# A change to a kernel

A Trainium2 kernel in Tile for eight cores. Each change is traced through the code before it is run; then its result is given, and at the end why.

## The inputs

From the reference program:

~~~python
D_MODEL = 1024
BATCH = 1
SEQ = 256
DEPTH = 2
CHUNK = 64
EPS = 1e-6
PLE_DIM = 256
D_FF = 2816
FFN_RES = 0.5
N_EVEN = (DEPTH + 1) // 2
N_ODD = DEPTH // 2
GLA_HEADS = 4
GLA_V = D_MODEL // 2
GLA_DV = GLA_V // GLA_HEADS
GLA_QK = GLA_V // 2
GLA_DK = GLA_QK // GLA_HEADS
GLA_RANK = 16
GLA_GATE_TEMP = 16.0
LRU_WIDTH = D_MODEL // 2
LRU_BLOCKS = 8
LRU_BW = LRU_WIDTH // LRU_BLOCKS
CONV_W = 4
LRU_C = 8.0
MIX0_SPLITS = [int(c) for c in np.cumsum([GLA_QK, GLA_QK, GLA_V, GLA_V, GLA_RANK, LRU_WIDTH])]
MIX0_COLS = 2 * GLA_QK + 2 * GLA_V + GLA_RANK + 2 * LRU_WIDTH
MIX0_OUT = GLA_V + LRU_WIDTH
HG_DK = 128
HG_HEADS = D_MODEL // HG_DK
HG_DV = 128
HG_K = HG_HEADS * HG_DK
HG_V = HG_HEADS * HG_DV
MIX1_SPLITS = [HG_K, 2 * HG_K, 2 * HG_K + HG_V]
MIX1_COLS = 2 * HG_K + 2 * HG_V
kernel_name = 'hybrid_gla_rglru_hgrn2_macaron_ple'
~~~

The reference program's inputs, by name, type and shape, before any split over the cores:

~~~text
x: bfloat16 [1, 256, 1024]
p: bfloat16 [2, 1, 256, 256]
ffn_norm: bfloat16 [2, 2, 1024]
ffn_w1: bfloat16 [2, 2, 1024, 2816]
ffn_w3: bfloat16 [2, 2, 1024, 2816]
ffn_w2: bfloat16 [2, 2, 2816, 1024]
mix_norm: bfloat16 [2, 1024]
ple_norm: bfloat16 [2, 1024]
ple_proj: bfloat16 [2, 256, 1024]
ple_gate: bfloat16 [2, 1024, 1024]
final_norm: bfloat16 [1024]
m0_w_in: bfloat16 [1, 1024, 2576]
gla_gate_up: bfloat16 [1, 16, 256]
gla_gate_bias: bfloat16 [1, 256]
gla_head_norm: bfloat16 [1, 128]
lru_conv_w: bfloat16 [1, 4, 512]
lru_conv_b: bfloat16 [1, 512]
lru_wa: bfloat16 [1, 8, 64, 64]
lru_ba: bfloat16 [1, 512]
lru_wx: bfloat16 [1, 8, 64, 64]
lru_bx: bfloat16 [1, 512]
lru_lambda: bfloat16 [1, 512]
m0_w_out: bfloat16 [1, 1024, 1024]
m1_w_in: bfloat16 [1, 1024, 4096]
hgrn_lb_logits: bfloat16 [2, 1024]
hgrn_head_norm: bfloat16 [1, 128]
m1_w_out: bfloat16 [1, 1024, 1024]
~~~

## The kernel

This version passes the check below. Lines that stand in the diff are not repeated here, as marked.

~~~python
from concourse import mybir
import concourse.bass as bass
BF = mybir.dt.bfloat16
F32 = mybir.dt.float32
I32 = mybir.dt.int32
AF = mybir.ActivationFunctionType
OP = mybir.AluOpType
ALL = ("core_a", "core_b", "hbm")
# ... lines 9 to 14 stand in the diff
        "ffn_norm": (None, None, ALL),
        "ffn_w1": (None, None, None, ALL),
        "ffn_w3": (None, None, None, ALL),
        "ffn_w2": (None, None, ALL, None),
        "mix_norm": (None, ALL),
        "ple_norm": (None, ALL),
        "ple_proj": (None, None, ALL),
        "ple_gate": (None, None, ALL),
        "final_norm": (ALL,),
        "gla_gate_up": (None, None, ("core_a", "core_b")),
        "gla_gate_bias": (None, ("core_a", "core_b")),
        "gla_head_norm": (None, "hbm"),
        "lru_conv_w": (None, None, ALL),
        "lru_conv_b": (None, ALL),
        "lru_wa": (None, ALL, None, None),
        "lru_ba": (None, ALL),
        "lru_wx": (None, ALL, None, None),
        "lru_bx": (None, ALL),
        "lru_lambda": (None, ALL),
        "hgrn_lb_logits": (None, ALL),
        "m1_w_out": (None, ALL, None),
    }
def kernel(tc, ins, outs):
    nc = tc.nc
    with (
        tc.sbuf_pool(name="wp", bufs=1) as wp,
        tc.sbuf_pool(name="sb", bufs=2) as sb,
        tc.psum_pool(name="pp", bufs=1) as pp,
    ):
        Kernel(tc, nc, ins, outs, wp, sb, pp).run()
class Kernel:
    def __init__(self, tc, nc, ins, outs, wp, sb, pp):
        self.tc, self.nc, self.ins, self.outs = tc, nc, ins, outs
        self.wp, self.sb, self.pp = wp, sb, pp
    def bank(self, tag, bufs):
        return self.pp.tile([128, 512], F32, tag=tag, bufs=bufs, name=tag)
    def u(self):
        return self.bank("u", 3)
    def o(self):
        return self.bank("o", 2)
    def consts(self):
        nc, wp = self.nc, self.wp
        self.idf = wp.tile([128, 128], F32, name="idf")
        nc.gpsimd.memset(self.idf[:], 0.0)
        nc.gpsimd.affine_select(out=self.idf[:], in_=self.idf[:], compare_op=OP.not_equal, fill=1.0,
                                base=0, pattern=[[-1, 128]], channel_multiplier=1)
        self.idb = wp.tile([128, 128], BF, name="idb")
        nc.vector.tensor_copy(self.idb[:], self.idf[:])
        self.idh = wp.tile([128, 128], BF, name="idh")
        nc.vector.tensor_scalar_mul(self.idh[:], self.idf[:], 0.5)
        self.ones_b = wp.tile([128, 8], BF, name="ones_b")
# ... lines 66 to 71 stand in the diff
        nc, wp = self.nc, self.wp
        self.xl = wp.tile([128, 2, 128], BF, name="xl")
        nc.sync.dma_start(out=self.xl[:], in_=self.ins["x"][0].rearrange("(h p) d -> p h d", p=128))
        vr = wp.tile([40, 128], BF, name="vr")
        nc.vector.memset(vr[:], 0.0)
        i = self.ins
        q = nc.scalar
        q.dma_start(out=vr[0:4, :], in_=i["ffn_norm"][:, :, :].rearrange("a b d -> (a b) d"))
        q.dma_start(out=vr[4:6, :], in_=i["mix_norm"][:, :])
        q.dma_start(out=vr[6:8, :], in_=i["ple_norm"][:, :])
        q.dma_start(out=vr[8:9, :], in_=i["final_norm"][:].unsqueeze(0))
        q.dma_start(out=vr[9:11, :], in_=i["hgrn_lb_logits"][:, :])
        q.dma_start(out=vr[11:12, :], in_=i["hgrn_head_norm"][:, :])
        q.dma_start(out=vr[12:13, 0:64], in_=i["gla_head_norm"][:, :])
        q.dma_start(out=vr[13:17, 64:128], in_=i["lru_conv_w"][0])
        q.dma_start(out=vr[17:18, 64:128], in_=i["lru_conv_b"][:, :])
        q.dma_start(out=vr[18:19, 64:128], in_=i["lru_ba"][:, :])
        q.dma_start(out=vr[19:20, 64:128], in_=i["lru_bx"][:, :])
        q.dma_start(out=vr[20:21, 64:128], in_=i["lru_lambda"][:, :])
        self.vr = vr
    def vecs(self):
        nc, wp = self.nc, self.wp
        ps = self.o()
        nc.tensor.matmul(ps[:, 0:40], self.vr[:, :], self.idb[0:40, 0:40], start=True, stop=True)
        self.vc = wp.tile([128, 40], F32, name="vc")
        nc.vector.tensor_copy(self.vc[:], ps[:, 0:40])
        self.cols = dict(
            ffn=lambda l, s: self.vc[:, 2 * l + s:2 * l + s + 1],
            mix=lambda l: self.vc[:, 4 + l:5 + l],
# ... lines 101 to 124 stand in the diff
        pT = self.wp.tile([128, 2, 256], BF, name=f"pT{l}")
        ps = self.o()
        for k in range(2):
            for h in range(2):
                nc.tensor.matmul(ps[:, k * 256 + h * 128:k * 256 + h * 128 + 128],
                                 pl[:, h, k * 128:(k + 1) * 128], self.idb[:], start=True, stop=True)
        nc.vector.tensor_copy(pT[:].rearrange("p a b -> p (a b)"), ps[:])
        ps2 = self.o()
        for k in range(2):
            nc.tensor.matmul(ps2[:, 0:256], wj[:, k], pT[:, k], start=k == 0, stop=k == 1)
        pp_ = self.wp.tile([128, 256], F32, name=f"pp{l}")
        nc.vector.tensor_scalar_mul(pp_[:], ps2[:, 0:256], 0.5)
        return pp_
    def load_m1(self):
        nc, wp, ins = self.nc, self.wp, self.ins
        pid = self.pid
# ... lines 141 to 152 stand in the diff
        pid = self.pid
        head = pid >> 1
        half = pid & 1
        w = ins["m0_w_in"][0].rearrange("(k p) f -> p k f", p=128)
# ... lines 157 to 181 stand in the diff
        lT = wp.tile([16, 8, 128], BF, name="lT")
        for a in range(2):
            ps = self.o()
            for k in range(4):
                nc.tensor.matmul(ps[0:16, k * 128:(k + 1) * 128], m["wl"][:, a * 4 + k], self.idb[:], start=True, stop=True)
            nc.vector.tensor_copy(lT[:, a * 4:a * 4 + 4].rearrange("p a b -> p (a b)"), ps[0:16, :])
        ps = self.o()
        for k in range(8):
            nc.tensor.matmul(ps[:, k * 64:(k + 1) * 64], lT[:, k], m["up"][:], start=True, stop=True)
        nc.vector.tensor_copy(m["wt"][:, :, 192:256], ps[:].rearrange("p (k f) -> p k f", k=8))
        sm = wp.tile([128, 128], F32, name="sm")
        nc.vector.memset(sm[:], 1.0)
        nc.gpsimd.affine_select(out=sm[:], in_=sm[:], compare_op=OP.is_gt, fill=0.0, base=0,
                                pattern=[[-1, 128]], channel_multiplier=1)
        ind = wp.tile([128, 2], BF, name="ind")
        nc.vector.memset(ind[:], 0.0)
        nc.vector.memset(ind[0:64, 0:1], 1.0)
        nc.vector.memset(ind[64:128, 1:2], 1.0)
        m["ind"] = ind
        nc.vector.memset(sm[64:128, 0:64], 0.0)
        smb = wp.tile([128, 128], BF, name="smb")
        nc.vector.tensor_copy(smb[:], sm[:])
        m["sm"] = smb
        R = slice(64, 128)
        vc = self.vc
        lw = wp.tile([128, 4, 3, 128], BF, name="lw")
        nc.vector.memset(lw[R], 0.0)
        for j in range(4):
            cw = vc[R, 13 + j:14 + j]
            nc.vector.tensor_scalar_mul(lw[R, j, 0, 64:128], m["wa"][R, 0], cw)
            nc.vector.tensor_scalar_mul(lw[R, j, 1, 64:128], m["wa"][R, 1], cw)
            nc.vector.tensor_scalar_mul(lw[R, j, 2, 64:128], self.idf[R, 64:128], cw)
        m["lw"] = lw
        wz = wp.tile([128, 2, 128], BF, name="wz")
        nc.vector.memset(wz[R], 0.0)
        nc.vector.tensor_copy(wz[R, :, 64:128], m["wa"][R])
        cbb = wp.tile([128, 1], BF, name="cbb")
        nc.vector.tensor_copy(cbb[R], vc[R, 17:18])
        ps = self.o()
        nc.tensor.matmul(ps[:, 0:1], wz[R, 0], cbb[R], start=True, stop=True)
        nc.tensor.matmul(ps[:, 1:2], wz[R, 1], cbb[R], start=True, stop=True)
        bz = wp.tile([128, 2], F32, name="bz")
        nc.vector.tensor_add(bz[R], ps[R, 0:2], vc[R, 18:20])
        m["bz"] = bz
        t = wp.tile([128, 4], F32, name="lamt")
        lam = vc[R, 20:21]
        nc.vector.scalar_tensor_tensor(t[R, 0:1], lam, -1.0, lam, OP.mult, OP.min)
        nc.scalar.activation(t[R, 1:2], t[R, 0:1], AF.Exp)
        nc.scalar.activation(t[R, 1:2], t[R, 1:2], AF.Ln, bias=1.0)
# ... lines 231 to 237 stand in the diff
        S = wp.tile([64, 128], F32, name="S0")
        nc.vector.memset(S[:], 0.0)
        m["S"] = S
        cb = wp.tile([128, 3 + 256], BF, name="cbuf")
        nc.vector.memset(cb[R, 0:3], 0.0)
        m["cbuf"] = cb
        m["h"] = wp.tile([128, 256], F32, name="hs")
        m["hc"] = 0.0
    def prep_m1(self):
        nc, wp = self.nc, self.wp
        t = wp.tile([128, 4], F32, name="lbt")
        nc.vector.tensor_sub(t[:, 0:1], self.vc[:, 10:11], self.vc[:, 9:10])
        nc.scalar.activation(t[:, 1:2], t[:, 0:1], AF.Tanh, scale=0.5)
        nc.vector.tensor_scalar(t[:, 2:3], t[:, 1:2], 0.25, 0.75, OP.mult, OP.add)
        nc.vector.tensor_scalar(t[:, 3:4], t[:, 1:2], -0.25, 0.25, OP.mult, OP.add)
# ... lines 253 to 258 stand in the diff
        pay = sb.tile([128, H], BF, tag=f"pay{h}", name="pay")
# ... lines 260 to 293 stand in the diff
        ps = self.stb[h][:, 384:512]
        nc.tensor.matmul(ps[:, 0:H], rcol[:].to_broadcast([128, 128]), self.idf[:], start=True, stop=True, skip_group_check=True)
# ... lines 296 to 356 stand in the diff
        ops = []
        for b in range(2):
            ps = self.o()
            for dt in range(4):
# ... lines 361 to 442 stand in the diff
            for j in range(4):
                nc.tensor.matmul(pg[:, n * H:(n + 1) * H], lw[HI, j, n], cb[HI, h * H + j:h * H + j + H],
                                 start=j == 0, stop=j == 3)
# ... lines 446 to 475 stand in the diff
            nc.tensor.matmul(psf[:, 0:H], wf[:, k, 0:128], xg[:, k], start=k == 0, stop=k == 7)
# ... lines 477 to 487 stand in the diff
        nc.vector.tensor_scalar(f[:], f[:], m["c2"], m["c1"], OP.mult, OP.add)
# ... lines 489 to 495 stand in the diff
        nc.vector.tensor_mul(kd[:].rearrange("p (c t) -> p c t", c=2), kk[:].rearrange("p (c t) -> p c t", c=2), D[:, :, 1:65])
        vs = T("vs", [128, 128], BF)
        nc.scalar.activation(vs[:], psv[:, 0:128], AF.Copy, scale=rcol[:])
        qg = T("qg", [128, 2, H], F32)
        nc.vector.tensor_mul(qg[:], psq[:, 0:2 * H].rearrange("p (a b) -> p a b", a=2),
                             rb[:].unsqueeze(1).to_broadcast([128, 2, H]))
        q = T("qb", [128, H], BF)
# ... lines 503 to 535 stand in the diff
        sq = sb.tile([128, H], BF, tag=f"sq{h}", name="sq")
# ... lines 537 to 602 stand in the diff
~~~

## The check

Each version is built for the chip and then run in the instruction-level simulator with its race detector on. The run must end, and the outputs must be finite and agree with the reference within bounds. A version can fail by a data race, a semaphore race, a deadlock, NaN or inf, wrong values, a read of memory that it has not written, or a refusal by the build. The simulator fills memory that was never written with NaN and refuses most reads of bytes that still belong to an earlier tile. Tile gives a tile its slot at its first write; tiles of one tag take their slots in the order in which the code first writes them, while other ready work may be reordered; a deadlock over slots is found when the kernel is built. The race detector takes semaphore waits and drains, with what follows from them, as order. Queue order serves between TensorE's matmuls and transposes, except in the row-tile case below; on another engine it does not order a compute instruction's write after an earlier compute instruction's read, whatever the distance. It also counts as data races, when nothing orders them, two engines on one PSUM bank and 32-partition quadrant, reads included; two matmuls from different row tiles of one tiling mode into one bank and quadrant; and two Pool instructions in which different Q7 cores both read or both write the same 16 partitions, the cores being counted from each operand's start partition. A wait on an engine's compute instruction covers its earlier compute instructions. Most reads of SBUF or PSUM bytes last written under another tensor's name are refused, padding included.

## Change 1, to the kernel above

~~~diff
--- before.py
+++ after.py
@@ -9,6 +9,7 @@
 G = [list(range(8))]
 EPS = 1e-6
 H = 128
+MM = 58
 def input_shard_spec():
     return {
         "x": (None, None, ALL),
@@ -66,6 +67,8 @@
         nc.vector.memset(self.ones_b[:], 1.0)
         self.ones_f = wp.tile([128, 8], F32, name="ones_f")
         nc.vector.memset(self.ones_f[:], 1.0)
+        self.nhalf = wp.tile([128, 1], F32, name="nhalf")
+        nc.vector.memset(self.nhalf[:], -0.5)
         self.zeros = wp.tile([128, 64], F32, name="zeros")
         nc.vector.memset(self.zeros[:], 0.0)
     def load_x(self):
@@ -101,24 +104,39 @@
             ple=lambda l: self.vc[:, 6 + l:7 + l],
             fin=self.vc[:, 8:9],
         )
+    def piece(self, us, out, in_):
+        self.pieces.append((us, out, in_))
+    def feed(self, us, dep=None):
+        while self.pieces and us > 0.25:
+            cost, out, in_ = self.pieces.pop(0)
+            d = self.nc.sync.dma_start(out=out, in_=in_)
+            if dep is not None:
+                self.tc.add_manual_dep(d.ins, dep.ins.name,
+                                       mybir.DependencyInfo(mybir.DependencyClass.Sync, mybir.DependencyReason.DATA),
+                                       reason="pace weight loads")
+            us -= cost
     def load_ffn(self, l, s):
-        nc, wp, ins = self.nc, self.wp, self.ins
+        wp, ins = self.wp, self.ins
         w1 = wp.tile([128, 8, 352], BF, name=f"w1_{l}{s}")
         w3 = wp.tile([128, 8, 352], BF, name=f"w3_{l}{s}")
         w2 = wp.tile([128, 3, 1024], BF, name=f"w2_{l}{s}")
-        nc.sync.dma_start(out=w1[:], in_=ins["ffn_w1"][l, s].rearrange("(k p) f -> p k f", p=128))
-        nc.sync.dma_start(out=w3[:], in_=ins["ffn_w3"][l, s].rearrange("(k p) f -> p k f", p=128))
-        nc.sync.dma_start(out=w2[:, 0:2], in_=ins["ffn_w2"][l, s, 0:256].rearrange("(k p) f -> p k f", p=128))
-        nc.sync.dma_start(out=w2[0:96, 2], in_=ins["ffn_w2"][l, s, 256:352])
+        s1 = ins["ffn_w1"][l, s].rearrange("(k p) f -> p k f", p=128)
+        s3 = ins["ffn_w3"][l, s].rearrange("(k p) f -> p k f", p=128)
+        for k in (0, 4):
+            self.piece(1.09, w1[:, k:k + 4], s1[:, k:k + 4])
+            self.piece(1.09, w3[:, k:k + 4], s3[:, k:k + 4])
+        for k in range(2):
+            self.piece(0.79, w2[:, k], ins["ffn_w2"][l, s, k * 128:(k + 1) * 128])
+        self.piece(0.6, w2[0:96, 2], ins["ffn_w2"][l, s, 256:352])
         return w1, w3, w2
     def load_ple(self, l):
-        nc, wp, ins = self.nc, self.wp, self.ins
+        wp, ins = self.wp, self.ins
         wg = wp.tile([128, 8, 128], BF, name=f"wg{l}")
-        nc.sync.dma_start(out=wg[:], in_=ins["ple_gate"][l].rearrange("(k p) f -> p k f", p=128))
+        self.piece(1.46, wg[:], ins["ple_gate"][l].rearrange("(k p) f -> p k f", p=128))
         wj = wp.tile([128, 2, 128], BF, name=f"wj{l}")
-        nc.sync.dma_start(out=wj[:], in_=ins["ple_proj"][l].rearrange("(k p) f -> p k f", p=128))
+        self.piece(0.36, wj[:], ins["ple_proj"][l].rearrange("(k p) f -> p k f", p=128))
         pl = wp.tile([128, 2, 256], BF, name=f"pl{l}")
-        nc.sync.dma_start(out=pl[:], in_=ins["p"][l, 0].rearrange("(h p) d -> p h d", p=128))
+        self.piece(0.36, pl[:], ins["p"][l, 0].rearrange("(h p) d -> p h d", p=128))
         return wg, wj, pl
     def prep_ple(self, l, wj, pl):
         nc = self.nc
@@ -141,12 +159,12 @@
         w = ins["m1_w_in"][0].rearrange("(k p) f -> p k f", p=128)
         wt = wp.tile([128, 8, 256], BF, name="m1wt")
         wf = wp.tile([128, 8, 384], BF, name="m1wf")
-        nc.sync.dma_start(out=wt[:, :, 0:128], in_=w[:, :, bass.ds(pid * 128 + 2048, 128)])
-        nc.sync.dma_start(out=wf[:, :, 0:128], in_=w[:, :, bass.ds(pid * 128 + 1024, 128)])
-        nc.sync.dma_start(out=wf[:, :, 128:256], in_=w[:, :, bass.ds(pid * 128, 128)])
-        nc.sync.dma_start(out=wf[:, :, 256:384], in_=w[:, :, bass.ds(pid * 128 + 3072, 128)])
+        self.piece(1.46, wt[:, :, 0:128], w[:, :, bass.ds(pid * 128 + 2048, 128)])
+        self.piece(1.46, wf[:, :, 0:128], w[:, :, bass.ds(pid * 128 + 1024, 128)])
+        self.piece(1.46, wf[:, :, 128:256], w[:, :, bass.ds(pid * 128, 128)])
+        self.piece(1.46, wf[:, :, 256:384], w[:, :, bass.ds(pid * 128 + 3072, 128)])
         wo = wp.tile([128, 1024], BF, name="m1wo")
-        nc.sync.dma_start(out=wo[:], in_=ins["m1_w_out"][0])
+        self.piece(1.46, wo[:], ins["m1_w_out"][0])
         return wt, wf, wo
     def load_m0(self):
         nc, wp, ins = self.nc, self.wp, self.ins
@@ -157,25 +175,24 @@
         wt = wp.tile([128, 8, 256], BF, name="m0wt")
         wf = wp.tile([128, 8, 256], BF, name="m0wf")
         wl = wp.tile([128, 8, 16], BF, name="m0wl")
-        d = nc.sync.dma_start
-        d(out=wl[:], in_=w[:, :, 1536:1552])
-        d(out=wt[:, :, 0:64], in_=w[:, :, bass.ds(pid * 64 + 512, 64)])
-        d(out=wt[:, :, 64:128], in_=w[:, :, bass.ds(head * 128 + (1 - half) * 64 + 512, 64)])
-        d(out=wt[:, :, 128:192], in_=w[:, :, bass.ds(head * 64 + 256, 64)])
-        d(out=wf[:, :, 0:64], in_=w[:, :, bass.ds(pid * 64 + 1024, 64)])
-        d(out=wf[:, :, 64:128], in_=w[:, :, bass.ds(pid * 64 + 2064, 64)])
-        d(out=wf[:, :, 128:192], in_=w[:, :, bass.ds(head * 64, 64)])
-        d(out=wf[:, :, 192:256], in_=w[:, :, bass.ds(pid * 64 + 1552, 64)])
+        self.piece(0.73, wl[:], w[:, :, 1536:1552])
+        self.piece(0.73, wt[:, :, 0:64], w[:, :, bass.ds(pid * 64 + 512, 64)])
+        self.piece(0.73, wt[:, :, 64:128], w[:, :, bass.ds(head * 128 + (1 - half) * 64 + 512, 64)])
+        self.piece(0.73, wt[:, :, 128:192], w[:, :, bass.ds(head * 64 + 256, 64)])
+        self.piece(0.73, wf[:, :, 0:64], w[:, :, bass.ds(pid * 64 + 1024, 64)])
+        self.piece(0.73, wf[:, :, 64:128], w[:, :, bass.ds(pid * 64 + 2064, 64)])
+        self.piece(0.73, wf[:, :, 128:192], w[:, :, bass.ds(head * 64, 64)])
+        self.piece(0.73, wf[:, :, 192:256], w[:, :, bass.ds(pid * 64 + 1552, 64)])
         wo = wp.tile([128, 1024], BF, name="m0wo")
-        d(out=wo[0:64], in_=ins["m0_w_out"][0, bass.ds(pid * 64, 64)])
-        d(out=wo[64:128], in_=ins["m0_w_out"][0, bass.ds(pid * 64 + 512, 64)])
+        self.piece(0.4, wo[0:64], ins["m0_w_out"][0, bass.ds(pid * 64, 64)])
+        self.piece(0.4, wo[64:128], ins["m0_w_out"][0, bass.ds(pid * 64 + 512, 64)])
         up = wp.tile([16, 64], BF, name="m0up")
-        d(out=up[:], in_=ins["gla_gate_up"][0])
+        self.piece(0.02, up[:], ins["gla_gate_up"][0])
         bb = wp.tile([128, 64], BF, name="m0bb")
-        d(out=bb[:], in_=ins["gla_gate_bias"][0].partition_broadcast(128))
+        self.piece(0.05, bb[:], ins["gla_gate_bias"][0].partition_broadcast(128))
         wa = wp.tile([128, 2, 64], BF, name="lruw")
-        d(out=wa[64:128, 0], in_=ins["lru_wa"][0, 0])
-        d(out=wa[64:128, 1], in_=ins["lru_wx"][0, 0])
+        self.piece(0.05, wa[64:128, 0], ins["lru_wa"][0, 0])
+        self.piece(0.05, wa[64:128, 1], ins["lru_wx"][0, 0])
         return dict(wt=wt, wf=wf, wl=wl, wo=wo, up=up, bb=bb, wa=wa)
     def prep_m0(self, m):
         nc, wp = self.nc, self.wp
@@ -231,7 +248,10 @@
         nc.vector.tensor_scalar(t[R, 2:3], lam, 0.0, None, OP.min)
         nc.vector.tensor_sub(t[R, 2:3], t[R, 2:3], t[R, 1:2])
         nc.vector.tensor_scalar_mul(t[R, 3:4], t[R, 2:3], 8.0)
+        l16 = wp.tile([128, 1], F32, name="l16")
+        nc.vector.tensor_scalar_mul(l16[R], t[R, 2:3], 16.0)
         m["l8"] = t[R, 3:4]
+        m["l16"] = l16[R]
         hn = wp.tile([128, 1], F32, name="hn8")
         nc.vector.tensor_scalar_mul(hn[:], vc[:, 12:13], 0.125)
         m["hn8"] = hn
@@ -253,6 +273,12 @@
         S = wp.tile([128, 128], F32, name="S1")
         nc.vector.memset(S[:], 0.0)
         return dict(c1=t[:, 2:3], c2=t[:, 3:4], S=S)
+    def stats_send(self, h, sq):
+        nc, sb = self.nc, self.sb
+        stp = self.stb[h][:, 128:256]
+        nc.tensor.matmul(stp[0:1, 0:H], self.ones_b[:, 0:1], sq[:], start=True, stop=True, skip_group_check=True)
+        sts = sb.tile([1, H], F32, tag=f"sts{h}", name="sts")
+        return sts, nc.vector.tensor_copy(sts[:], stp[0:1, 0:H])
     def post(self, h, gcol):
         nc, sb, tc = self.nc, self.sb, self.tc
         xr = self.xres[h]
@@ -260,34 +286,30 @@
         nc.vector.tensor_scalar_mul(pay[:], xr[:, 0:H], gcol)
         sq = sb.tile([128, H], BF, tag=f"sq{h}", name="sq")
         nc.scalar.activation(sq[:], xr[:, 0:H], AF.Square)
-        stp = self.stb[h][:, 128:256]
-        nc.tensor.matmul(stp[0:1, 0:H], self.ones_b[:, 0:1], sq[:], start=True, stop=True, skip_group_check=True)
-        sts = sb.tile([1, H], F32, tag=f"sts{h}", name="sts")
-        nc.vector.tensor_copy(sts[:], stp[0:1, 0:H])
         xg = sb.tile([128, 8, H], BF, tag=f"xg{h}", name="xg")
         ssr = sb.tile([8, H], F32, tag=f"ssr{h}", name="ssr")
-        with tc.collective(replica_groups=G, shared_outs=[xg[:], ssr[:]], sems=2, stream=f"s{h}") as cc:
+        with tc.collective(replica_groups=G, shared_outs=[xg[:]], sems=1, stream=f"g{h}") as cc:
             inc = cc.remote_dma_broadcast_einops(xg[:], pay[:], remote_sem=cc.sems[0], repeat="R p f -> S p R f")
-            inc2 = cc.remote_dma_broadcast_einops(ssr[:], sts[:], remote_sem=cc.sems[1], repeat="R p f -> S (R p) f")
             cc.wait_inc(cc.sems[0], inc, acquire=[xg[:]])
-            cc.wait_inc(cc.sems[1], inc2, acquire=[ssr[:]])
-        rcol = self.rstd_col(h, ssr[:], self.ones_f[0:8, 0:1], 1.0 / 1024)
-        return xg, rcol, self.bcast(h, rcol)
+        yield 8 * MM, 450
+        sts, cp = self.stats_send(h, sq)
+        with tc.collective(replica_groups=G, shared_outs=[ssr[:]], sems=1, stream=f"t{h}") as cc:
+            inc = cc.remote_dma_broadcast_einops(ssr[:], sts[:], remote_sem=cc.sems[0], repeat="R p f -> S (R p) f")
+            cc.wait_inc(cc.sems[0], inc, acquire=[ssr[:]])
+        self.feed(0.7, cp)
+        self.act[h] = (xg, ssr)
+        yield MM, 1800
+    def rstd(self, h, ssr):
+        return self.rstd_col(h, ssr[:], self.ones_f[0:8, 0:1], 1.0 / 1024)
     def rstd_col(self, h, lhsT, rhs, scale, tag=""):
         nc, sb = self.nc, self.sb
         ps = self.stb[h][:, 256:257]
         h = f"{tag}{h}"
         nc.tensor.matmul(ps[:, 0:1], lhsT, rhs, start=True, stop=True, skip_group_check=True)
-        w = sb.tile([128, 4], F32, tag=f"ms{h}", name="ms")
-        hv, t, y = w[:, 0:1], w[:, 1:2], w[:, 2:3]
+        ms = sb.tile([128, 1], F32, tag=f"ms{h}", name="ms")
+        nc.vector.tensor_scalar(ms[:], ps, scale, EPS, OP.mult, OP.add)
         rcol = sb.tile([128, 1], F32, tag=f"rc{h}", name="rc")
-        nc.vector.tensor_scalar(hv, ps[:, 0:1], scale * 0.5, EPS * 0.5, OP.mult, OP.add)
-        nc.vector.tensor_scalar(t.bitcast(I32), hv.bitcast(I32), 1, None, OP.logical_shift_right)
-        nc.vector.tensor_scalar(y.bitcast(I32), t.bitcast(I32), -1, 0x5F3759DF - 0x400000, OP.mult, OP.add)
-        for dst in (y, rcol[:]):
-            nc.vector.tensor_mul(t, y, y)
-            nc.vector.tensor_mul(t, t, hv)
-            nc.vector.scalar_tensor_tensor(dst, t, 1.5, y, OP.subtract, OP.mult)
+        nc.gpsimd.tensor_tensor(rcol[:], ms[:], self.nhalf[:], op=OP.pow)
         return rcol
     def bcast(self, h, rcol, tag="rb"):
         nc, sb = self.nc, self.sb
@@ -296,61 +318,84 @@
         rb = sb.tile([128, H], F32, tag=f"{tag}{h}", name="rb")
         nc.vector.tensor_copy(rb[:], ps[:, 0:H])
         return rb
-    def scatter_reduce(self, h, ops, idm):
+    def scatter_reduce(self, h, ops, idm, pe):
         nc, sb, tc = self.nc, self.sb, self.tc
         snd = sb.tile([128, 8, H], BF, tag=f"snd{h}", name="snd")
-        for b in range(2):
-            dst = snd[:, 4 * b:4 * b + 4].rearrange("p a b -> p (a b)")
-            if b == 0:
-                nc.vector.tensor_copy(dst, ops[b][:])
-            else:
-                nc.scalar.copy(dst, ops[b][:])
+        flat = snd[:].rearrange("p a b -> p (a b)")
+        nc.vector.tensor_copy(flat[:, 0:512], ops[0][:])
+        cp = nc.scalar.copy(flat[:, 512:1024], ops[1][:])
         rcv = sb.tile([128, 8, H], BF, tag=f"rcv{h}", name="rcv")
-        with tc.collective(replica_groups=G, shared_outs=[rcv[:]], sems=1, stream=f"s{h}") as cc:
+        with tc.collective(replica_groups=G, shared_outs=[rcv[:]], sems=1, stream=f"a{h}") as cc:
             inc = cc.remote_dma_broadcast_einops(rcv[:], snd[:], remote_sem=cc.sems[0], rearrange="R p S f -> S p R f")
             cc.wait_inc(cc.sems[0], inc, acquire=[rcv[:]])
+        self.feed(1.6, cp)
+        yield pe, 2700
         for r in range(8):
             nc.tensor.matmul(self.xres[h][:, 0:H], idm[:], rcv[:, r], start=False, stop=r == 7, skip_group_check=True)
-    def ffn(self, h, act, w):
+    def ffn(self, h, w):
         nc, sb = self.nc, self.sb
         w1, w3, w2 = w
-        xg, rcol, rb = act
+        xg, ssr = self.act[h]
         a = sb.tile([128, 3, H], BF, tag=f"a{h}", name="a")
-        for m in range(3):
+        pss = []
+        def up(m):
             M = 128 if m < 2 else 96
             ps = self.u()
             for i, wt in enumerate((w1, w3)):
                 for k in range(8):
                     nc.tensor.matmul(ps[0:M, i * H:(i + 1) * H], wt[:, k, m * 128:m * 128 + M], xg[:, k],
                                      start=k == 0, stop=k == 7)
+            pss.append(ps)
+        def act(m, rb):
+            M = 128 if m < 2 else 96
+            ps = pss[m]
             t = sb.tile([128, 2, H], BF, tag=f"t{h}", name="t")
             nc.vector.tensor_mul(t[0:M], ps[0:M, 0:2 * H].rearrange("p (a b) -> p a b", a=2),
                                  rb[0:M].unsqueeze(1).to_broadcast([M, 2, H]))
             s = sb.tile([128, H], BF, tag=f"s{h}", name="s")
             nc.scalar.activation(s[0:M], t[0:M, 0], AF.Silu)
             nc.vector.tensor_mul(a[0:M, m], s[0:M], t[0:M, 1])
-        ops = []
-        for b in range(2):
-            ps = self.o()
-            for dt in range(4):
-                for m in range(3):
-                    M = 128 if m < 2 else 96
+        def down(b, ms):
+            for m in ms:
+                M = 128 if m < 2 else 96
+                for dt in range(4):
                     c = (4 * b + dt) * 128
-                    nc.tensor.matmul(ps[:, dt * H:(dt + 1) * H], w2[0:M, m, c:c + 128], a[0:M, m],
-                                     start=m == 0, stop=m == 2)
-            ops.append(ps)
-        self.scatter_reduce(h, ops, self.idh)
-    def ple(self, h, act, wg, pp_):
+                    nc.tensor.matmul(ops[b][:, dt * H:(dt + 1) * H], w2[0:M, m, c:c + 128], a[0:M, m],
+                                     start=m == 0 and dt == 0, stop=m == 2, skip_group_check=True)
+        up(0)
+        rcol = self.rstd(h, ssr)
+        yield 16 * MM, 0
+        up(1)
+        rb = self.bcast(h, rcol)
+        act(0, rb)
+        act(1, rb)
+        yield 16 * MM, 0
+        up(2)
+        act(2, rb)
+        yield 16 * MM, 0
+        ops = [self.o(), self.o()]
+        down(0, (0, 1))
+        down(1, (0, 1))
+        yield 16 * MM, 150
+        down(0, (2,))
+        down(1, (2,))
+        yield from self.scatter_reduce(h, ops, self.idh, 8 * MM)
+    def ple(self, h, wg, pp_):
         nc, sb = self.nc, self.sb
-        xg, rcol, rb = act
+        xg, ssr = self.act[h]
         ps = self.u()
         for k in range(8):
             nc.tensor.matmul(ps[:, 0:H], wg[:, k], xg[:, k], start=k == 0, stop=k == 7)
+        yield 8 * MM, 300
+        rcol = self.rstd(h, ssr)
+        yield 10, 900
+        rb = self.bcast(h, rcol)
         t = sb.tile([128, H], F32, tag=f"pt{h}", name="pt")
         nc.vector.tensor_mul(t[:], ps[:, 0:H], rb[:])
         nc.scalar.activation(t[:], t[:], AF.Tanh, scale=0.5)
         up = sb.tile([128, H], BF, tag=f"pu{h}", name="pu")
         nc.vector.scalar_tensor_tensor(up[:], t[:], 1.0, pp_[:, h * H:(h + 1) * H], OP.add, OP.mult)
+        yield 260, 1400
         nc.tensor.matmul(self.xres[h][:, 0:H], self.idb[:], up[:], start=False, stop=True, skip_group_check=True)
     def w_out(self, h, wo, og):
         nc = self.nc
@@ -361,82 +406,51 @@
                 c = (4 * b + dt) * 128
                 nc.tensor.matmul(ps[:, dt * H:(dt + 1) * H], wo[:, c:c + 128], og[:], start=True, stop=True)
             ops.append(ps)
-        self.scatter_reduce(h, ops, self.idb)
-    def mix0(self, h, act, m):
+        yield from self.scatter_reduce(h, ops, self.idb, 8 * MM)
+    def mix0(self, h, m):
         nc, sb = self.nc, self.sb
-        xg, rcol, rb = act
+        xg, ssr = self.act[h]
         LO, HI = slice(0, 64), slice(64, 128)
-        psT = self.u()
-        for k in range(8):
-            nc.tensor.matmul(psT[:, 0:256], xg[:, k], m["wt"][:, k], start=k == 0, stop=k == 7)
+        T = lambda name, shape, dt: sb.tile(shape, dt, tag=f"{name}{h}", name=name, bufs=1)
         psF = self.u()
         for i in range(2):
             for k in range(8):
                 nc.tensor.matmul(psF[:, i * H:(i + 1) * H], m["wf"][:, k, i * 128:(i + 1) * 128], xg[:, k],
                                  start=k == 0, stop=k == 7)
-        T = lambda name, shape, dt: sb.tile(shape, dt, tag=f"{name}{h}", name=name, bufs=1)
+        rcol = self.rstd(h, ssr)
+        yield 16 * MM, 0
+        psT = self.u()
+        for k in range(8):
+            nc.tensor.matmul(psT[:, 0:256], xg[:, k], m["wt"][:, k], start=k == 0, stop=k == 7)
+        rb = self.bcast(h, rcol)
         z = T("z", [128, 64], F32)
         nc.vector.scalar_tensor_tensor(z[:], psT[:, 192:256], rcol[:], m["bb"][:], OP.mult, OP.add)
         za = T("za", [128, 64], F32)
         nc.vector.scalar_tensor_tensor(za[:], z[:], -1.0, z[:], OP.mult, OP.min)
         nc.scalar.activation(za[:], za[:], AF.Exp)
         nc.scalar.activation(za[:], za[:], AF.Ln, bias=1.0)
+        vk = T("vk", [128, 192], BF)
+        nc.scalar.activation(vk[:], psT[:, 0:192], AF.Copy, scale=rcol[:])
         nc.vector.tensor_scalar(z[:], z[:], -1.0, 0.0, OP.mult, OP.max)
         lf = T("lf", [128, 64], BF)
         nc.vector.tensor_add(lf[:], z[:], za[:])
-        ps = self.u()
-        nc.tensor.matmul(ps[:, 0:64], m["sm"][:], lf[:], start=True, stop=True)
-        nc.tensor.matmul(ps[0:64, 64:66], lf[:], m["ind"][:], start=True, stop=True)
+        gx = T("gx", [128, 2, H], F32)
+        nc.vector.tensor_mul(gx[:, 1], psF[:, H:2 * H], rb[:])
+        cb = m["cbuf"]
+        nc.gpsimd.tensor_copy(cb[HI, 3 + h * H:3 + (h + 1) * H], gx[HI, 1])
+        nc.vector.tensor_mul(gx[:, 0], psF[:, 0:H], rb[:])
+        q = T("q", [64, H], BF)
+        nc.gpsimd.tensor_copy(q[:], gx[LO, 1])
+        yield 16 * MM + 260, 1000
+        st = self.stb[h]
+        nc.tensor.matmul(st[:, 0:64], m["sm"][:], lf[:], start=True, stop=True, skip_group_check=True)
+        nc.tensor.matmul(st[0:64, 64:66], lf[:], m["ind"][:], start=True, stop=True, skip_group_check=True)
         D = T("D", [128, 64], F32)
-        nc.scalar.activation(D[:], ps[:, 0:64], AF.Exp, scale=-1.0 / 16)
+        nc.scalar.activation(D[:], st[:, 0:64], AF.Exp, scale=-1.0 / 16)
         g2 = T("g2", [64, 2], F32)
-        nc.scalar.activation(g2[:], ps[0:64, 64:66], AF.Exp, scale=-1.0 / 16)
+        nc.scalar.activation(g2[:], st[0:64, 64:66], AF.Exp, scale=-1.0 / 16)
         kd = T("kd", [128, 64], BF)
-        nc.vector.scalar_tensor_tensor(kd[:], psT[:, 128:192], rcol[:], D[:], OP.mult, OP.mult)
-        vs = T("vs", [128, 128], BF)
-        nc.scalar.activation(vs[:], psT[:, 0:128], AF.Copy, scale=rcol[:])
-        gx = T("gx", [128, 2, H], F32)
-        nc.vector.tensor_mul(gx[:], psF[:, 0:2 * H].rearrange("p (a b) -> p a b", a=2),
-                             rb[:].unsqueeze(1).to_broadcast([128, 2, H]))
-        q = T("q", [64, H], BF)
-        nc.vector.tensor_copy(q[:], gx[LO, 1])
-        cb = m["cbuf"]
-        nc.vector.tensor_copy(cb[HI, 3 + h * H:3 + (h + 1) * H], gx[HI, 1])
-        kv = []
-        for c in range(2):
-            R = slice(64 * c, 64 * c + 64)
-            pk = self.u()
-            nc.tensor.matmul(pk[0:64, 0:128], kd[R], vs[R], start=True, stop=True)
-            kv.append(pk)
-        po = self.u()
-        for c in range(2):
-            S = T(f"S{c}", [64, 128], F32)
-            nc.vector.scalar_tensor_tensor(S[:], m["S"][:], g2[:, c:c + 1], kv[c][0:64, 0:128], OP.mult, OP.add)
-            m["S"] = S
-            Sb = T(f"Sb{c}", [64, 128], BF)
-            nc.vector.tensor_copy(Sb[:], S[:])
-            nc.tensor.matmul(po[:, 64 * c:64 * c + 64], Sb[:], q[:, 64 * c:64 * c + 64], start=True, stop=True)
-        osq = T("osq", [128, H], BF)
-        nc.scalar.activation(osq[:], po[:, 0:H], AF.Square)
-        og = T("og", [64, H], F32)
-        nc.vector.tensor_scalar_mul(og[:], po[LO, 0:H], m["hn8"][LO])
-        rco = self.rstd_col(h, osq[:], self.ones_b[:, 0:1], 1.0 / (64 * 128), "o")
-        rbo = self.bcast(h, rco, "rbo")
-        zz = T("zz", [128, H], F32)
-        nc.vector.tensor_scalar(zz[LO], gx[LO, 0], -43.0, None, OP.max)
-        t = T("gt", [128, H], F32)
-        nc.vector.tensor_mul(t[HI], gx[HI, 0], gx[HI, 0])
-        nc.vector.tensor_scalar(t[HI], t[HI], 0.044715 * 1.5957691216057308, 1.5957691216057308, OP.mult, OP.add)
-        nc.vector.tensor_mul(t[HI], t[HI], gx[HI, 0])
-        nc.vector.tensor_scalar(zz[HI], t[HI], -43.0, None, OP.max)
-        nc.scalar.activation(zz[:], zz[:], AF.Exp, scale=-1.0)
-        nc.scalar.activation(zz[:], zz[:], AF.Ln, bias=1.0)
-        nc.scalar.activation(zz[:], zz[:], AF.Exp, scale=-1.0)
-        sg = T("sg", [128, H], F32)
-        nc.vector.tensor_mul(sg[:], zz[:], gx[:, 0])
-        oy = T("oy", [128, H], BF)
-        nc.vector.tensor_mul(og[:], og[:], sg[LO])
-        nc.vector.tensor_mul(oy[LO], og[:], rbo[LO])
+        nc.vector.tensor_mul(kd[:], vk[:, 128:192], D[:])
         lw = m["lw"]
         pg = self.u()
         for n in range(3):
@@ -446,30 +460,76 @@
         e = T("e", [128, 2, H], F32)
         for n in range(2):
             nc.vector.tensor_scalar(e[HI, n], pg[HI, n * H:(n + 1) * H], m["bz"][HI, n:n + 1], -43.0, OP.add, OP.max)
+        xc = T("xc", [128, H], F32)
+        nc.vector.tensor_scalar(xc[HI], pg[HI, 2 * H:3 * H], self.vc[HI, 17:18], None, OP.add)
         nc.scalar.activation(e[HI], e[HI], AF.Exp, scale=-1.0)
         nc.scalar.activation(e[HI], e[HI], AF.Ln, bias=1.0)
         r = T("r", [128, H], F32)
         nc.scalar.activation(r[HI], e[HI, 0], AF.Exp, scale=-1.0)
+        m2 = T("m2", [128, H], F32)
+        nc.scalar.activation(m2[HI], r[HI], AF.Exp, scale=m["l16"])
         av = T("av", [128, H], F32)
         nc.scalar.activation(av[HI], r[HI], AF.Exp, scale=m["l8"])
-        m2 = T("m2", [128, H], F32)
-        nc.vector.tensor_mul(m2[HI], av[HI], av[HI])
-        nc.vector.tensor_scalar(m2[HI], m2[HI], -1.0, 1.0, OP.mult, OP.add)
-        nc.vector.tensor_scalar(m2[HI], m2[HI], 1e-18, None, OP.max)
-        nc.scalar.activation(m2[HI], m2[HI], AF.Ln)
+        nc.vector.tensor_scalar(m2[HI], m2[HI], 1.0 - 2.0 ** -24, None, OP.min)
+        nc.scalar.activation(m2[HI], m2[HI], AF.Ln, scale=-1.0, bias=1.0)
         nc.vector.scalar_tensor_tensor(m2[HI], m2[HI], 0.5, e[HI, 1], OP.mult, OP.subtract)
         nc.scalar.activation(m2[HI], m2[HI], AF.Exp)
         uu = T("uu", [128, H], F32)
-        nc.vector.scalar_tensor_tensor(uu[HI], pg[HI, 2 * H:3 * H], self.vc[HI, 17:18], m2[HI], OP.add, OP.mult)
+        nc.vector.tensor_mul(uu[HI], xc[HI], m2[HI])
         hs = m["h"]
         nc.vector.tensor_tensor_scan(hs[HI, h * H:(h + 1) * H], av[HI], uu[HI], m["hc"], OP.mult, OP.add)
         m["hc"] = hs[HI, (h + 1) * H - 1:(h + 1) * H]
+        yield 14 * MM, 500
+        kv = []
+        for c in range(2):
+            R = slice(64 * c, 64 * c + 64)
+            pk = self.u()
+            nc.tensor.matmul(pk[0:64, 0:128], kd[R], vk[R, 0:128], start=True, stop=True)
+            kv.append(pk)
+        Sp = m["S"]
+        Sbs = []
+        for c in range(2):
+            Sb = T(f"Sb{c}", [64, 128], BF)
+            nc.vector.scalar_tensor_tensor(Sb[:], Sp[:], g2[:, c:c + 1], kv[c][0:64, 0:128], OP.mult, OP.add)
+            S = T(f"S{c}", [64, 128], F32)
+            nc.vector.scalar_tensor_tensor(S[:], Sp[:], g2[:, c:c + 1], kv[c][0:64, 0:128], OP.mult, OP.add)
+            Sp = S
+            Sbs.append(Sb)
+        m["S"] = Sp
+        yield 2 * MM, 500
+        po = self.u()
+        nc.tensor.matmul(po[:, 0:64], Sbs[0][:], q[:, 0:64], start=True, stop=True)
+        yield MM, 400
+        nc.tensor.matmul(po[:, 64:128], Sbs[1][:], q[:, 64:128], start=True, stop=True)
+        osq = T("osq", [128, H], BF)
+        nc.scalar.activation(osq[:], po[:, 0:H], AF.Square)
+        zz = T("zz", [128, H], F32)
+        nc.vector.tensor_scalar(zz[LO], gx[LO, 0], -43.0, None, OP.max)
+        t = T("gt", [128, H], F32)
+        nc.gpsimd.tensor_mul(t[HI], gx[HI, 0], gx[HI, 0])
+        nc.gpsimd.tensor_scalar(t[HI], t[HI], 0.044715 * 1.5957691216057308, 1.5957691216057308, OP.mult, OP.add)
+        nc.gpsimd.tensor_mul(t[HI], t[HI], gx[HI, 0])
+        nc.vector.tensor_scalar(zz[HI], t[HI], -43.0, None, OP.max)
+        nc.scalar.activation(zz[:], zz[:], AF.Exp, scale=-1.0)
+        nc.scalar.activation(zz[:], zz[:], AF.Ln, bias=1.0)
+        nc.scalar.activation(zz[:], zz[:], AF.Exp, scale=-1.0)
+        sg = T("sg", [128, H], F32)
+        nc.vector.tensor_mul(sg[:], zz[:], gx[:, 0])
+        og = T("og", [64, H], F32)
+        nc.vector.scalar_tensor_tensor(og[:], po[LO, 0:H], m["hn8"][LO], sg[LO], OP.mult, OP.mult)
+        oy = T("oy", [128, H], BF)
         nc.vector.tensor_mul(oy[HI], hs[HI, h * H:(h + 1) * H], sg[HI])
-        self.w_out(h, m["wo"], oy)
-    def mix1(self, h, act, w, m):
+        yield MM, 350
+        rco = self.rstd_col(h, osq[:], self.ones_b[:, 0:1], 1.0 / (64 * 128), "o")
+        yield 10, 950
+        rbo = self.bcast(h, rco, "rbo")
+        nc.vector.tensor_mul(oy[LO], og[:], rbo[LO])
+        yield 260, 700
+        yield from self.w_out(h, m["wo"], oy)
+    def mix1(self, h, w, m):
         nc, sb = self.nc, self.sb
         wt, wf, wo = w
-        xg, rcol, rb = act
+        xg, ssr = self.act[h]
         T = lambda name, shape, dt: sb.tile(shape, dt, tag=f"{name}{h}", name=name, bufs=1)
         psf = self.u()
         for k in range(8):
@@ -477,11 +537,14 @@
         psv = self.u()
         for k in range(8):
             nc.tensor.matmul(psv[:, 0:128], xg[:, k], wt[:, k, 0:128], start=k == 0, stop=k == 7)
+        rcol = self.rstd(h, ssr)
+        yield 16 * MM, 0
         psq = self.u()
         for i in range(2):
             for k in range(8):
                 nc.tensor.matmul(psq[:, i * H:(i + 1) * H], wf[:, k, 128 + i * 128:256 + i * 128], xg[:, k],
                                  start=k == 0, stop=k == 7)
+        rb = self.bcast(h, rcol)
         f = T("f", [128, H], F32)
         nc.vector.tensor_mul(f[:], psf[:, 0:H], rb[:])
         nc.scalar.activation(f[:], f[:], AF.Tanh, scale=0.5)
@@ -489,7 +552,7 @@
         kk = T("kk", [128, H], F32)
         nc.gpsimd.tensor_scalar(kk[:], f[:], -1.0, 1.0, OP.mult, OP.add)
         D = T("Dp", [128, 2, 65], F32)
-        nc.vector.memset(D[:, :, 64:65], 1.0)
+        nc.gpsimd.memset(D[:, :, 64:65], 1.0)
         kd = T("kdT", [128, H], BF)
         for c in range(2):
             nc.vector.tensor_tensor_scan(D[:, c, 63::-1], f[:, 64 * c:64 * c + 64][:, ::-1], self.zeros[:], 1.0, OP.mult, OP.add)
@@ -503,33 +566,45 @@
         nc.scalar.activation(q[:], qg[:, 0], AF.Silu)
         sg = T("sg", [128, H], F32)
         nc.scalar.activation(sg[:], qg[:, 1], AF.Silu)
+        yield 16 * MM + 260, 2400
         pkt = self.u()
         nc.tensor.matmul(pkt[:, 0:128], kd[:], self.idb[:], start=True, stop=True)
         kt = T("kt", [128, 128], BF)
-        nc.scalar.copy(kt[:], pkt[:, 0:128])
+        nc.vector.tensor_copy(kt[:], pkt[:, 0:128])
+        yield MM, 400
         kv = []
         for c in range(2):
             R = slice(64 * c, 64 * c + 64)
             pk = self.u()
             nc.tensor.matmul(pk[:, 0:128], kt[R], vs[R], start=True, stop=True)
             kv.append(pk)
+        Sp = m["S"]
+        Sbs = []
+        for c in range(2):
+            Sb = T(f"Tb{c}", [128, 128], BF)
+            nc.vector.scalar_tensor_tensor(Sb[:], Sp[:], D[:, c, 0:1], kv[c][:, 0:128], OP.mult, OP.add)
+            S = T(f"T{c}", [128, 128], F32)
+            nc.vector.scalar_tensor_tensor(S[:], Sp[:], D[:, c, 0:1], kv[c][:, 0:128], OP.mult, OP.add)
+            Sp = S
+            Sbs.append(Sb)
+        m["S"] = Sp
+        yield 2 * MM, 500
         po = self.u()
-        for c in range(2):
-            S = T(f"S{c}", [128, 128], F32)
-            nc.vector.scalar_tensor_tensor(S[:], m["S"][:], D[:, c, 0:1], kv[c][:, 0:128], OP.mult, OP.add)
-            m["S"] = S
-            Sb = T(f"Sb{c}", [128, 128], BF)
-            nc.vector.tensor_copy(Sb[:], S[:])
-            nc.tensor.matmul(po[:, 64 * c:64 * c + 64], Sb[:], q[:, 64 * c:64 * c + 64], start=True, stop=True)
+        nc.tensor.matmul(po[:, 0:64], Sbs[0][:], q[:, 0:64], start=True, stop=True)
+        yield MM, 400
+        nc.tensor.matmul(po[:, 64:128], Sbs[1][:], q[:, 64:128], start=True, stop=True)
         osq = T("osq", [128, H], BF)
         nc.scalar.activation(osq[:], po[:, 0:H], AF.Square)
         og = T("og1", [128, H], F32)
         nc.vector.scalar_tensor_tensor(og[:], po[:, 0:H], self.vc[:, 11:12], sg[:], OP.mult, OP.mult)
+        yield MM, 350
         rco = self.rstd_col(h, osq[:], self.ones_b[:, 0:1], 1.0 / 128, "o")
+        yield 10, 950
         rbo = self.bcast(h, rco, "rbo")
         oy = T("oy", [128, H], BF)
         nc.vector.tensor_mul(oy[:], og[:], rbo[:])
-        self.w_out(h, wo, oy)
+        yield 260, 700
+        yield from self.w_out(h, wo, oy)
     def final(self, h):
         nc, sb, tc = self.nc, self.sb, self.tc
         xr = self.xres[h]
@@ -537,66 +612,86 @@
         nc.scalar.activation(sq[:], xr[:, 0:H], AF.Square)
         xs = sb.tile([128, H], BF, tag=f"xs{h}", name="xs")
         nc.vector.tensor_scalar_mul(xs[:], xr[:, 0:H], self.cols["fin"])
-        stp = self.stb[h][:, 128:256]
-        nc.tensor.matmul(stp[0:1, 0:H], self.ones_b[:, 0:1], sq[:], start=True, stop=True, skip_group_check=True)
-        sts = sb.tile([1, H], F32, tag=f"sts{h}", name="sts")
-        nc.vector.tensor_copy(sts[:], stp[0:1, 0:H])
+        yield MM, 450
+        sts, cp = self.stats_send(h, sq)
         ps = self.u()
         nc.tensor.matmul(ps[:, 0:128], xs[:], self.idb[:], start=True, stop=True)
         pay = sb.tile([128, 128], BF, tag=f"pay{h}", name="pay")
         nc.scalar.copy(pay[:], ps[:, 0:128])
         xg = sb.tile([128, 8, 128], BF, tag=f"xg{h}", name="xg")
         ssr = sb.tile([8, H], F32, tag=f"ssr{h}", name="ssr")
-        with tc.collective(replica_groups=G, shared_outs=[xg[:], ssr[:]], sems=2, stream=f"s{h}") as cc:
+        with tc.collective(replica_groups=G, shared_outs=[xg[:], ssr[:]], sems=2, stream=f"g{h}") as cc:
             inc2 = cc.remote_dma_broadcast_einops(ssr[:], sts[:], remote_sem=cc.sems[1], repeat="R p f -> S (R p) f")
             inc = cc.remote_dma_broadcast_einops(xg[:], pay[:], remote_sem=cc.sems[0], repeat="R p f -> S p R f")
             cc.wait_inc(cc.sems[1], inc2, acquire=[ssr[:]])
             cc.wait_inc(cc.sems[0], inc, acquire=[xg[:]])
-        rcol = self.rstd_col(h, ssr[:], self.ones_f[0:8, 0:1], 1.0 / 1024)
+        yield 2 * MM, 1800
+        rcol = self.rstd(h, ssr)
         ob = sb.tile([128, 1024], BF, tag=f"ob{h}", name="ob")
         nc.vector.tensor_scalar_mul(ob[:], xg[:].rearrange("p a b -> p (a b)"), rcol[:])
         nc.sync.dma_start(out=self.outs[0][0, h * H:(h + 1) * H], in_=ob[:])
+        yield 10, 0
+    def flow(self, h):
+        c = self.cols
+        nc = self.nc
+        yield from self.post(h, c["ffn"](0, 0))
+        yield from self.ffn(h, self.w00)
+        yield from self.post(h, c["mix"](0))
+        yield from self.mix0(h, self.m0)
+        yield from self.post(h, c["ffn"](0, 1))
+        yield from self.ffn(h, self.w01)
+        yield from self.post(h, c["ple"](0))
+        if h == 0:
+            self.pp0 = self.prep_ple(0, self.p0[1], self.p0[2])
+        yield from self.ple(h, self.p0[0], self.pp0)
+        yield from self.post(h, c["ffn"](1, 0))
+        yield from self.ffn(h, self.w10)
+        yield from self.post(h, c["mix"](1))
+        yield from self.mix1(h, self.w1m, self.m1)
+        yield from self.post(h, c["ffn"](1, 1))
+        yield from self.ffn(h, self.w11)
+        yield from self.post(h, c["ple"](1))
+        if h == 0:
+            self.pp1 = self.prep_ple(1, self.p1[1], self.p1[2])
+        yield from self.ple(h, self.p1[0], self.pp1)
+        yield from self.final(h)
     def run(self):
-        nc = self.nc
+        nc, tc = self.nc, self.tc
         self.pid = nc.sync.partition_id()
+        self.pieces = []
+        self.act = [None, None]
         self.load_x()
-        w00 = self.load_ffn(0, 0)
-        m0 = self.load_m0()
-        w01 = self.load_ffn(0, 1)
-        p0 = self.load_ple(0)
-        w10 = self.load_ffn(1, 0)
-        w1m = self.load_m1()
-        w11 = self.load_ffn(1, 1)
-        p1 = self.load_ple(1)
+        self.w00 = self.load_ffn(0, 0)
+        self.m0 = self.load_m0()
+        self.w01 = self.load_ffn(0, 1)
+        self.p0 = self.load_ple(0)
+        self.w10 = self.load_ffn(1, 0)
+        self.w1m = self.load_m1()
+        self.w11 = self.load_ffn(1, 1)
+        self.p1 = self.load_ple(1)
         self.consts()
+        nc.scalar.preload_act_table_set("silu_and_others")
         self.vecs()
-        nc.scalar.preload_act_table_set("silu_and_others")
         HH = range(2)
         res = self.bank("res", 1)
         self.xres = [res[:, h * H:(h + 1) * H] for h in HH]
         self.stb = [self.bank(f"st{h}", 1) for h in HH]
         for h in HH:
             nc.tensor.matmul(self.xres[h], self.xl[:, h], self.idb[:], start=h == 0, stop=True, skip_group_check=True)
-        c = self.cols
-        act = [self.post(h, c["ffn"](0, 0)) for h in HH]
-        m1 = self.prep_m1()
-        def stage(fn, nxt):
-            for h in HH:
-                fn(h)
-                if nxt is not None:
-                    act[h] = self.post(h, nxt)
-        stage(lambda h: self.ffn(h, act[h], w00), c["mix"](0))
-        nc.scalar.preload_act_table_set("natural_log_exp_and_others")
-        self.prep_m0(m0)
-        stage(lambda h: self.mix0(h, act[h], m0), c["ffn"](0, 1))
-        nc.scalar.preload_act_table_set("silu_and_others")
-        stage(lambda h: self.ffn(h, act[h], w01), c["ple"](0))
-        pp0 = self.prep_ple(0, p0[1], p0[2])
-        stage(lambda h: self.ple(h, act[h], p0[0], pp0), c["ffn"](1, 0))
-        stage(lambda h: self.ffn(h, act[h], w10), c["mix"](1))
-        stage(lambda h: self.mix1(h, act[h], w1m, m1), c["ffn"](1, 1))
-        stage(lambda h: self.ffn(h, act[h], w11), c["ple"](1))
-        pp1 = self.prep_ple(1, p1[1], p1[2])
-        stage(lambda h: self.ple(h, act[h], p1[0], pp1), None)
-        for h in HH:
-            self.final(h)
+        self.m1 = self.prep_m1()
+        self.feed(13.0)
+        self.prep_m0(self.m0)
+        with tc.manual_schedule(engines={mybir.EngineType.PE, mybir.EngineType.SP}):
+            flows = [self.flow(h) for h in HH]
+            ready = [0.0, 0.0]
+            pe = 0.0
+            live = [True, True]
+            while any(live):
+                h = min((i for i in HH if live[i]), key=lambda i: (ready[i], i))
+                try:
+                    dur, lat = next(flows[h])
+                except StopIteration:
+                    live[h] = False
+                    continue
+                pe = max(pe, ready[h]) + dur
+                ready[h] = pe + lat
~~~

### Trace

1. Inventory, in diff order.
- `MM = 58` is a cost constant; `nhalf` is a new [128,1] F32 tile set to -0.5.
- `piece`/`feed`: weight DMAs are appended to the list `self.pieces` and issued only when `feed(us)` pops them, optionally with a manual Sync dependency.
- `load_ffn`, `load_ple`, `load_m1`, `load_m0`: each `dma_start` becomes a `piece`, or two in `load_ffn` for w1, w3 and `w2[:, 0:2]`. The tiles (w1, w3, w2, wg, wj, pl, m1wt, m1wf, m1wo, m0wt, m0wf, m0wl, m0wo, m0up, m0bb, lruw) are unchanged.
- `prep_m0`: new tile `l16`. `stats_send`: ones-matmul into `stb[h][:,128:256]`, copied to `sts{h}`.
- `post`: split into two collectives, streams `g{h}` and `t{h}`, one semaphore each; a `feed(0.7)`.
- `rstd_col`: the shift-and-Newton chain becomes one Pool `pow`.
- `scatter_reduce`: stream `a{h}`, `feed(1.6)`. `post`, `scatter_reduce`, `ffn`, `ple`, `w_out`, `mix0`, `mix1`, `final` become generators. `mix0` moves the gate sums from a `u` bank to `stb[h][:,0:66]`, merges v and k into `vk`, and moves some elementwise work to Pool. `mix1` renames S tags to T.
- `ffn`: `down` accumulates both `o` banks with one `start` per bank.
- `run`: loads become queued pieces, then `feed(13.0)`, then `prep_m0`, then a PE/SP manual schedule that steps two flows.

2. `nhalf` is written by `nc.vector.memset(self.nhalf[:], -0.5)` in `consts`, which runs ahead of every `rstd_col`. The `pow` reads SBUF `ms` and `nhalf` and writes SBUF `rcol`; Pool touches no PSUM here. The PSUM read stays on Vector (`tensor_scalar(ms[:], ps, ...)`). This place closes.

3. Does every weight DMA issue before its first reader? Formerly each `load_*` issued its own DMA, so all writes preceded the reads in program order. Now a write exists only after a `feed` pops it. Calls to `feed` on the printed lines are: `feed(13.0)` in `run`, `feed(0.7, cp)` in `post`, `feed(1.6, cp)` in `scatter_reduce`. The last two sit inside generators, which run only at `next(flows[h])`, after `self.prep_m0(self.m0)`. So `feed(13.0)` alone must cover everything `prep_m0` reads.

4. The queue at `feed(13.0)`, in order. From `load_ffn(0,0)`: four pieces of 1.09 (4.36), two of 0.79 (1.58), one of 0.6, total 6.54. From `load_m0`: wl, three of wt, four of wf, eight pieces of 0.73 (5.84); wo[0:64] 0.4; wo[64:128] 0.4; up 0.02; bb 0.05; wa 0.05; wa 0.05. Then come the pieces of `load_ffn(0,1)`.

5. The loop `while self.pieces and us > 0.25`, by hand:
- Start 13.0. First trip pops w1[0:4]: 11.91. Then w3: 10.82, w1[4:8]: 9.73, w3: 8.64, w2: 7.85, 7.06, 6.46.
- The eight 0.73 pieces: 5.73, 5.00, 4.27, 3.54, 2.81, 2.08, 1.35, 0.62.
- 0.62 > 0.25, so wo[0:64] pops: 0.22.
- 0.22 > 0.25 is false; the loop ends.
Sixteen DMAs are issued. Five m0 pieces stay queued: wo[64:128], up, bb, wa[64:128,0], wa[64:128,1]. The margin to the threshold is 0.03, far above any float rounding.

6. Which of those five does `prep_m0` read? It has `nc.tensor.matmul(ps[:, k * 64:(k + 1) * 64], lT[:, k], m["up"][:], ...)` for k = 0..7. `m["up"]` is the tile `m0up`, made by `up = wp.tile([16, 64], BF, name="m0up")`, whose only printed writer is `self.piece(0.02, up[:], ins["gla_gate_up"][0])`. That piece is still a Python tuple, with no instruction behind it. Further on, `nc.vector.tensor_scalar_mul(lw[R, j, 0, 64:128], m["wa"][R, 0], cw)` and `nc.vector.tensor_copy(wz[R, :, 64:128], m["wa"][R])` read `lruw`, also unwritten.

7. Can a later write rescue it? The first flow step that feeds is h=0's `post`: 0.7 pops wo[64:128] (0.30), up (0.28), bb (0.23) and stops. The second, h=1's, pops both wa pieces. These writes are traced after the reads, so dependency tracking sees a write after a read and holds the DMA behind the matmul, rather than making the matmul wait for data. Neither tile is memset anywhere printed, and each has its own name in `wp`. The wl piece that `prep_m0` also uses is among the sixteen issued, so the first stray read is `m["up"]`.

8. How it shows: a tile takes its slot at its first write, so a read of `m0up` ahead of any write has no written bytes behind it. That is a read of unwritten memory, whether the builder objects to the tile or the simulator meets NaN there. If the NaN went on, it would pass into `m["wt"][:, :, 192:256]` and the gate values.

9. Remaining places, briefly.
- `down`: `start=m == 0 and dt == 0` clears the bits of its whole bank once; dt 1..3 find clear bits and overwrite, and m = 1, 2 add, as the Trainium skill's page "PSUM — Partial Sum Buffer" describes for several groups in one bank. The two banks from `self.o()` are distinct, matching `bufs` of 2.
- `mix0`: `kd[R]` and `vk[R, 0:128]` use row tiles 0 and 64, but each writes a `pk` tile of its own from the `u` tag.
- `l16` is written on R and read only as `m["l16"] = l16[R]`.
- `mix0` sets `Sp = m["S"]`; its slots are `S0{h}`, `S1{h}` at `bufs=1` per half, with h=1 reading h=0's last one.
- `w01`: after the leftovers, h=1's first post also pops one w01 piece, and later feeds of 1.6 and 0.7 pop more well before `ffn(0,1)`; no fault was pursued there.

10. Forecast. The shortfall in `feed(13.0)` is pure host arithmetic and holds on every schedule: `m0up`, then `lruw`, are read by `prep_m0` before their loads exist. Any deadlock or race in the generator schedule would be only possible, and wrong values would come downstream. A read of never-written memory should come first. The residual doubt is whether the builder words it as its own refusal.

Verdict before the run: it reads memory that it has not written, or goes out of bounds (chance of passing: 3 in 100).

### Result

The version deadlocked.

~~~text
concourse.bass_interp.DeadlockException: Deadlock detected!
Tile o_486 (needed by I-488, InstMatmult from kernel.py::363) is waiting for a slot of tag 'o' (without tag= or offset=, a tile's tag is its name) of pool 'pp' (bufs=2); all of that tag's slots are held by o_468, o_469.
If the tiles on a line above must be live at the same time, raise bufs= for their tag or give some of them another tag.
Core 0, ins I-489, InstMatmult from kernel.py::363 deadlocked waiting for instruction I-488, InstMatmult from kernel.py::363 to start in instruction I-489
Core 0, ins I-490, InstMatmult from kernel.py::363 deadlocked waiting for instruction I-488, InstMatmult from kernel.py::363 to start in instruction I-490
Core 0, ins I-492, InstMatmult from kernel.py::363 deadlocked waiting for instruction I-489, InstMatmult from kernels/tile_own_7
~~~

## Trying a fix

Kernel line 363 is the matmul in `down`. `o_468` and `o_469` are the `o` pair of one `ffn`; its two `down(…, (0, 1))` calls make 16 matmuls. Then `yield 16 * MM, 150` lets the other flow take `o_486` for I-488. PE order is manual: the copies to `snd` that free the first pair need `down(…, (2,))`, queued behind I-488. I-489 and I-490 merely wait behind it; the message is cut at I-492. PSUM is full (3 + 2 + 1 + 2 banks), so `bufs` cannot grow. The pair must be allocated, filled and copied within one step, as in `w_out`. Separately, step 5's shortfall stands: `feed` needs more than 13.55 to issue the last `lruw` piece.

~~~diff
--- before.py
+++ after.py
@@ -377,8 +377,7 @@
         down(0, (0, 1))
         down(1, (0, 1))
-        yield 16 * MM, 150
         down(0, (2,))
         down(1, (2,))
-        yield from self.scatter_reduce(h, ops, self.idh, 8 * MM)
+        yield from self.scatter_reduce(h, ops, self.idh, 24 * MM)
     def ple(self, h, wg, pp_):
         nc, sb = self.nc, self.sb
@@ -680,5 +679,5 @@
             nc.tensor.matmul(self.xres[h], self.xl[:, h], self.idb[:], start=h == 0, stop=True, skip_group_check=True)
         self.m1 = self.prep_m1()
-        self.feed(13.0)
+        self.feed(14.0)
         self.prep_m0(self.m0)
         with tc.manual_schedule(engines={mybir.EngineType.PE, mybir.EngineType.SP}):
~~~

No `o` tile now crosses a yield. With 14.0, every `load_m0` piece precedes `prep_m0`, and later feeds stay ahead of their readers. Stepping the cost loop by hand keeps `u` within three banks: the two flows never hold `psf` and `psv` together. The main doubt is a hidden race, above all the Pool operations on partitions 64 to 127 beside full-height Pool operations such as `pow`, whose Q7 cores are counted from another start. Chance of passing: 50 in 100.

The patched version passed the check.

The pass confirms the deadlock's cure; the feed change was not tested alone, and the patched version was not run on a chip. The patch gives up the yield that let the other flow's matmuls run before m = 2. "The pair must be allocated, filled and copied within one step" is too strong: what may not fall behind the other flow's wait for a slot is a matmul that the pair's copies still need. The copies themselves run on Vector and Scalar, outside the manual order. The feared Pool race did not appear. The budget 14.0 stays tied to hand-summed costs: new pieces queued ahead of the last `lruw` piece upset it once they cost about 0.45 in all.

## Why change 1 failed

The message and the code give the deciding rule: with `bufs=2`, a third `o` tile waits until one of the first two has been read for the last time, and under `manual_schedule` PE cannot pass that wait. After h=0's sixth step `ready[0]` is 9432 while `ready[1]` is 8354, so the loop picks h=1. Before the change, `stage` ran `ffn` whole for one h before the other.

On a chip. The build stops while the instructions are being ordered, so no program exists and nothing reaches a chip.

The trace in hindsight. Step 9 stopped short: "The two banks from `self.o()` are distinct, matching `bufs` of 2." That holds within one flow, but the step counted one flow's tiles and assumed that the two flows never hold `o` together. The `yield` beside those lines, `bank("o", 2)` and the `ready` arithmetic printed in `run` show that they do, and six steps per flow suffice to see it. Step 10 then ranked a deadlock as only possible, without running the loop; it follows from the printed costs.

The arithmetic of steps 4 to 7 recounts correctly: `feed(13.0)` stops at 0.22 and leaves `up` and the `wa` pieces unissued before `prep_m0` reads them. The patched version feeds 14.0, which issues them. Whether that shortfall would have been the next failure was not run; the build stopped first, so ranking it first was wrong.

To carry over. When two instruction streams are interleaved by yields under a fixed PE order, list at each yield the pool slots whose evacuation still needs a later matmul of the same stream, and add the other stream's demand on the same tag. Step the picker with its real costs to see who runs next.
